# A change to a kernel

A Trainium2 kernel in Tile. Each change is traced through the code before it is run; then its result is given, and at the end why.

## The inputs

From the reference program:

~~~python
D_MODEL = 1024
BATCH = 1
SEQ = 256
DEPTH = 2
NORM_EPS = 1e-6
ROPE_THETA = 500000.0
A_HEADS = 4
A_HEAD_DIM = 64
A_WIDTH = A_HEADS * A_HEAD_DIM
A_DECAY_LORA = 64
A_ICLR_LORA = 64
A_GATE_LORA = 160
A_GN_EPS = 64e-5
A_SIZES = (A_WIDTH, A_WIDTH, A_WIDTH, A_DECAY_LORA, A_ICLR_LORA, A_GATE_LORA)
A_PROJ = sum(A_SIZES)
B_HEADS = 4
B_HEAD_DIM = 64
B_WIDTH = B_HEADS * B_HEAD_DIM
B_ROT_DIM = B_HEAD_DIM // 4
B_PATTERNS = ((128, 1), (512, 4), (2048, 16))
B_BLOCK = 128
B_PROJ = 3 * B_WIDTH
C_HEADS = 4
C_NOPE_DIM = 128
C_ROPE_DIM = 64
C_V_DIM = 128
C_Q_LORA = 256
C_KV_LORA = 128
C_WIDTH = C_HEADS * C_V_DIM
C_Q_BLOCK = 128
C_PROJ = C_Q_LORA + C_KV_LORA + C_ROPE_DIM
MIX_WIDTH = A_WIDTH + B_WIDTH + C_WIDTH
P_TOTAL = A_PROJ + B_PROJ + C_PROJ
D_FF = ((8 * D_MODEL + 767) // 768) * 256
GRID_W = 64
CTX_LEN = 256
N_MIXERS = 2
N_HEADS = 8
N_KV_HEADS = 2
HEAD_DIM = D_MODEL // N_HEADS
KV_REP = N_HEADS // N_KV_HEADS
Q_BLOCK = 128
WINDOW = 128
RMS_EPS = 1e-6
def setup_inputs(seed=0):
    out = dict(first_inputs(seed))
    for name, value in second_inputs(seed + 1).items():
        if name != "x":
            out[name + "_2"] = value
    return out
def setup_inputs(seed=0):
    import zlib
    import numpy as np
    out = dict(_drawn_inputs(seed))
    spreads = {}
    factors = {'a_decay_up': 4.263,
     'a_k_k': 5.293,
     'a_k_a': 4.251,
     'a_ln_w': 4.844,
     'a_ln_b': 4.436,
     'c_q_norm_g': 7.952,
     'c_kv_norm_g': 6.126,
     'norm1_gain_2': 8.0,
     'norm2_gain_2': 4.331,
     'q_norm_gain_2': 8.0,
     'k_norm_gain_2': 8.0,
     'attn_sinks_2': 8.0}
    for name, (base, spread) in spreads.items():
        noise = np.random.default_rng([zlib.crc32(name.encode()), seed]).standard_normal(out[name].shape)
        drawn = base * np.exp(spread * noise) if base else spread * noise
        out[name] = __import__('jax').numpy.asarray(drawn.astype(out[name].dtype))
    for name, factor in factors.items():
        out[name] = (out[name] * factor).astype(out[name].dtype)
    return out
~~~

## The kernel

This version passes the check below. Parts that the changes do not touch are left out, as marked.

~~~python
import itertools
import math
from contextlib import ExitStack, contextmanager
import numpy as np
import concourse.bass as bass
import concourse.tile as tile
from concourse import mybir
F32 = mybir.dt.float32
F32R = mybir.dt.float32r
BF16 = mybir.dt.bfloat16
F16 = mybir.dt.float16
I32 = mybir.dt.int32
# ... lines 13 to 15 left out
AX = mybir.AxisListType
PSUM = bass.MemoryType.PSUM
P = 128
D = 1024
S = 256
KD = D // P
L = 2
DFF = 2816
KF = DFF // P
EPS = 1e-6
# ... lines 26 to 40 left out
        self.parts = {}
    def start(self, group):
        self.g = group
        self.parts[group] = ([], [])
    def add(self, name, a, mask=False):
# ... lines 46 to 70 left out
    same = (s // CH) == (t // CH)
# ... lines 72 to 75 left out
        low = ((s // (2 * h)) == (t // (2 * h))) & ((s // h) % 2 == 1) & ((t // h) % 2 == 0)
# ... lines 77 to 106 left out
        self.ctx = ctx
        self.a = aps
        self.flip = 0
    def pool(self, name, bufs=1, space=None):
        kw = {} if space is None else {"space": space}
        return self.ctx.enter_context(self.tc.tile_pool(name=name, bufs=bufs, **kw))
# ... lines 113 to 118 left out
        self.ident = self.c("ident")
# ... lines 120 to 125 left out
    def rank(self, p):
        q = self.tc.cur_priority
        self.tc.cur_priority = p
        yield
        self.tc.cur_priority = q
# ... lines 131 to 137 left out
    def c(self, name):
        g, kind, o, n = CONSTS.where[name]
        return self.calls[g, kind][:, o : o + n]
    def split(self, src, hi, lo, eng="s", eng2="v"):
        nc = self.nc
        if eng == "s":
            nc.scalar.activation(hi, src, AF.Copy)
        else:
            nc.vector.tensor_copy(hi, src)
        e = nc.vector if eng2 == "v" else nc.gpsimd
        e.tensor_tensor(lo, src, hi.bitcast(F32), op=ALU.subtract)
    def mm3(self, out, a, b, start, stop):
        mm = self.nc.tensor.matmul
        if len(a) == 1:
            mm(out, a[0], b[0], start=start, stop=stop)
            return
        mm(out, a[0], b[0], start=start, stop=False)
        mm(out, a[0], b[1], start=False, stop=False)
        mm(out, a[1], b[0], start=False, stop=stop)
    def evac(self, out, in_, scale=None):
        self.flip ^= 1
        if not self.flip:
            self.nc.scalar.activation(out, in_, AF.Copy, scale=1.0 if scale is None else scale)
        elif scale is None:
            self.nc.vector.tensor_copy(out, in_)
        else:
            self.nc.vector.tensor_scalar(out, in_, scale, None, op0=ALU.mult)
    def rsqrt(self, pool, v, tag):
        nc = self.nc
        shape = list(v.shape)
# ... lines 168 to 177 left out
        for _ in range(1 if few else 3):
# ... lines 179 to 182 left out
    def gate_row(self, row, l, o, f, col, tile, psum):
        src = tile([P, 4, P], "gate_c")
        self.nc.vector.tensor_copy(src, self.mod[l][:, o + 4 * f : o + 4 * f + 4, col].unsqueeze(2).to_broadcast([P, 4, P]))
        ps = psum("gate_p")
        for j in range(4):
            self.nc.tensor.transpose(ps[:, j * P : (j + 1) * P], src[:, j], self.ident)
        self.evac(row, ps)
        return row
# ... lines 191 to 199 left out
def part(pair, *idx):
    return tuple(t[(slice(None),) + idx] for t in pair)
# ... lines 202 to 204 left out
class Sized:
    def __init__(self, pool, classes, own={}):
        self.pool = pool
        self.classes = classes
        self.own = own
    def tile(self, shape, dtype, tag=None, name=None, bufs=None):
        n = 2 if dtype == BF16 else 4
        for d in shape[1:]:
            n *= d
        for size, count in self.classes:
            if n <= size:
                return self.own.get(size, self.pool).tile(shape, dtype, tag=f"z{size}", name=name, bufs=count, padded_shape=None)
        raise ValueError(name)
    def pair(self, shape, name):
        return self.tile(shape, F32R, name=name + "_hi"), self.tile(shape, F32R, name=name + "_lo")
class Weights:
    def __init__(self, net, pool, raw, dma, split=2, low="v"):
        self.n, self.pool, self.raw, self.dma, self.bufs = net, pool, raw, dma, split
        self.low, self.i = low, 0
    def plain(self, src, kk, ncol, name="w"):
        w = self.pool.tile([P, kk, ncol], F32, tag="raw", name=name, bufs=self.raw)
        self.dma.dma_start(w, src)
        return w
    def load(self, src, kk, ncol, name="w"):
# ... lines 229 to 231 left out
        hi = self.pool.tile([P, kk, ncol], F32R, tag="hi", name=name + "_hi", bufs=self.bufs)
        lo = self.pool.tile([P, kk, ncol], F32R, tag="lo", name=name + "_lo", bufs=self.bufs)
        self.i += 1
        self.n.split(w, hi, lo, eng2=self.low[self.i % len(self.low)])
        return hi, lo
class First:
# ... lines 238 to 241 left out
        self.xp = xp
    @contextmanager
    def scope(self, name, zones, nw, banks, low="gv", split=2):
        tc = self.n.tc
        with ExitStack() as ctx:
            self.banks = banks
            self.pp = ctx.enter_context(tc.tile_pool(name=name + "p", bufs=1, space=PSUM))
            self.w = Weights(self.n, ctx.enter_context(tc.tile_pool(name=name + "w", bufs=1, reuse_waits="tile")), nw, self.nc.sync, split, low)
            self.cpool = ctx.enter_context(tc.tile_pool(name=name + "c", bufs=1, reuse_waits="tile"))
            self.zones = {z: Sized(ctx.enter_context(tc.tile_pool(name=name + z, bufs=1, reuse_waits="tile")), c) for z, c in zones.items()}
# ... lines 252 to 255 left out
    def psum(self, name="fps"):
        return self.pp.tile([P, 512], F32, tag=self.bank, name=name, bufs=self.banks[self.bank])
    def t(self, shape, name, dt=F32, bufs=None):
        return self.z.tile(shape, dt, tag=name, name=name, bufs=bufs)
# ... lines 260 to 290 left out
        c2 = float(np.float32(np.round((2 * math.pi - c1) * 2 ** 23) / 2 ** 23))
        c3 = float(np.float32(2 * math.pi - c1 - c2))
# ... lines 293 to 308 left out
        shape = [P, 2, nh, half]
        cb = cos.unsqueeze(2).to_broadcast(shape)
        sb = sin.unsqueeze(2).to_broadcast(shape)
# ... lines 312 to 320 left out
        ss = self.t([P, 2], "nss")
# ... lines 322 to 332 left out
        hT = self.zones["x"].pair([P, KD, S], name)
# ... lines 334 to 349 left out
        ps = self.psum()
        for b in range(2):
            nc.tensor.transpose(ps[:, b * P : (b + 1) * P], rr[:, b], n.ident)
        row = self.t([P, S], "nrow")
# ... lines 354 to 360 left out
    def mixers(self, l, x):
        nc, n, a = self.nc, self.n, self.a
        self.at("m", "w")
        hT, r = self.norm_T(x, self.vcol("attn_norm_g", l, 8), "hT", False)
        self.normed = n.last
        wv = a["w_in"][l].rearrange("(k p) c -> p k c", p=P)
        X, M = self.zones["x"], self.zones["m"]
# ... lines 368 to 383 left out
        row = self.token_row(r)
# ... lines 385 to 405 left out
        for _ in ml:
# ... lines 407 to 410 left out
        pss = []
# ... lines 412 to 414 left out
        for i, k0 in enumerate((4, 6, 2, 0)):
# ... lines 416 to 424 left out
    def ffn(self, l, x, after=None):
        nc, n, a = self.nc, self.n, self.a
        hT, _ = self.norm_T(x, self.vcol("ffn_norm_g", l, 8), "hT2")
# ... lines 428 to 442 left out
        pss = [self.psum(f"pd{i}") for i in range(4)]
# ... lines 444 to 461 left out
    def rwkv(self, l, pf, mix):
        nc, n, a = self.nc, self.n, self.a
        t = self.t
        V, A = nc.vector, nc.scalar
# ... lines 466 to 476 left out
        sq = t([P, 2, S], "r_sq")
# ... lines 478 to 518 left out
        V.tensor_scalar(al, al, 0.5, 0.5, op0=ALU.mult, op1=ALU.add)
        V.tensor_scalar(th, th, -0.5 * E05, -0.5 * E05, op0=ALU.mult, op1=ALU.add)
        w = t([P, 2, S], "r_w")
        V.tensor_scalar(w, th, EXPC[5], None, op0=ALU.mult)
# ... lines 523 to 532 left out
        V.scalar_tensor_tensor(Pc, w, 1.0, E, op0=ALU.add, op1=ALU.mult)
# ... lines 534 to 538 left out
        V.scalar_tensor_tensor(k2, k2, 1.0, k, op0=ALU.add, op1=ALU.mult)
# ... lines 540 to 545 left out
        V.tensor_tensor(kh, k2, rP, op=ALU.mult)
        V.tensor_tensor(bh, bb, rP, op=ALU.mult)
# ... lines 548 to 557 left out
        def block(b, out):
# ... lines 559 to 627 left out
            M = self.z.tile([P, 4, P], F32, tag="r_M", name="r_M")
# ... lines 629 to 695 left out
        V.tensor_tensor(yc, yf, pmn, op=ALU.subtract)
# ... lines 697 to 703 left out
        V.tensor_tensor(yT, yT, bo, op=ALU.add)
        V.tensor_tensor(yT, yT, gT, op=ALU.mult)
# ... lines 706 to 739 left out
        for c2 in range(2):
# ... lines 741 to 764 left out
        ps = self.psum("bo")
# ... lines 766 to 780 left out
        ss = self.z.tile([P, 4], F32, tag="css", name="css")
# ... lines 782 to 785 left out
        nc.vector.tensor_scalar(ss, ss, EPS, None, op0=ALU.add)
# ... lines 787 to 800 left out
        for c2 in range(2):
# ... lines 802 to 817 left out
        qn = self.t([P, 4, S], "c_qn")
# ... lines 819 to 842 left out
        qr = self.t([P, 2, 4, 64], "c_qr")
# ... lines 844 to 847 left out
        ps = self.psum()
# ... lines 849 to 854 left out
        scale = float(192 ** -0.5)
# ... lines 856 to 884 left out
class Second:
    def __init__(self, net, z, w, mm, tp=None, dma=None):
# ... lines 887 to 891 left out
        self.mm = mm
        self.tp = tp or mm
        self.dma = dma or net.nc.sync
        self.po = self.mm
    def psum(self, name="sps"):
        return self.mm[0].tile([P, 512], F32, tag=self.mm[1], name=name)
    def psumt(self, name="stp"):
        return self.tp[0].tile([P, 512], F32, tag=self.tp[1], name=name)
    def t(self, shape, name, dt=F32):
        return self.z.tile(shape, dt, name=name)
# ... lines 902 to 904 left out
        sc = pool.tile([P, KD, 32], F32, name="silu_c")
        nc.vector.memset(sc, 0.0)
        th = pool.tile([P, 16], F32, name="silu_t")
        nc.scalar.activation(th, cc, AF.Tanh, scale=0.5)
# ... lines 909 to 912 left out
    def attn_consts(self, l, pool, full=True):
        n, nc, a = self.n, self.nc, self.a
        if full:
            n.load_consts("attn", pool)
            self.ident16 = pool.tile([P, P], BF16, name="ident16")
            nc.vector.tensor_copy(self.ident16, n.ident)
        self.qkg = pool.tile([P, 2, P], F32, name="qkg")
        self.dma.dma_start(self.qkg[:, 0], a["q_norm_gain_2"][l : l + 1, :].to_broadcast([P, P]))
        self.dma.dma_start(self.qkg[:, 1], a["k_norm_gain_2"][l : l + 1, :].to_broadcast([P, P]))
        if full:
            self.sink = pool.tile([P, 8], F32, name="sink")
            self.dma.dma_start(self.sink, a["attn_sinks_2"][0:1, :].to_broadcast([P, 8]))
# ... lines 925 to 950 left out
    def modulated(self, xn, l, which, col, name, hT, each=None, scale=None):
# ... lines 952 to 972 left out
    def norm_mod(self, x, l, which, col, name, hT=None, each=None, keep=True):
        n, nc = self.n, self.nc
        ss = self.t([P, 2, 2], name + "s")
        for f in range(2):
            for b in range(2):
                fs = slice(f * 512, (f + 1) * 512)
                nc.scalar.activation(self.t([P, 512], name + "q"), x[:, b, fs], AF.Square, accum_out=ss[:, f, b : b + 1])
        v = self.t([P, 2], name + "v")
        nc.vector.tensor_tensor(v, ss[:, 0], ss[:, 1], op=ALU.add)
        nc.vector.tensor_scalar(v, v, 1.0 / D, EPS, op0=ALU.mult, op1=ALU.add)
        xn = self.t([P, 2, D], name + "n") if keep else x
        self.scaled(xn, x, n.rsqrt(self.z, v, "nr"))
        if hT is None:
            hT = self.z.pair([P, KD, S], name) if self.w is None or self.w.bufs else (self.t([P, KD, S], name),)
        return self.modulated(xn, l, which, col, name, hT, each)
    def final_norm(self, x, name, gcol, gains):
        n, nc = self.n, self.nc
        V, G = nc.vector, nc.gpsimd
        xn = self.t([P, 2, D], name + "n")
        junk = self.t([P, 2, 512], name + "j")
        ss = self.t([P, 4, 2], name + "s")
        for b in range(2):
            for f in range(2):
                fs = slice(f * 512, (f + 1) * 512)
# ... lines 997 to 1004 left out
        V.tensor_tensor(v2, v2, r1, op=ALU.mult)
        V.tensor_tensor(v2, v2, r1, op=ALU.mult)
        V.tensor_scalar(v2, v2, 1.0 / D, EPS, op0=ALU.mult, op1=ALU.add)
        r2 = n.rsqrt(self.z, v2, "ns")
        V.tensor_tensor(r2, r2, r1, op=ALU.mult)
        gs = self.t([P, KD], name + "g")
        V.tensor_tensor(gs, gcol, n.mod[0][:, 8:16, 0], op=ALU.mult)
        self.scaled(xn, x, r2)
        hT = self.modulated(xn, 0, 1, 0, name, self.z.pair([P, KD, S], name), scale=gs)
# ... lines 1014 to 1067 stand in the diff
        nk = nkb * P
        oT = self.z.pair([P, 8, S], "oT")
        per = 512 // nk
        def probs(h):
            g = h // 4
            pT = self.t([P, nkb, S], "pTh")
            for b0 in range(0, 2, per):
# ... lines 1075 to 1082 left out
                src = ps.rearrange("p (b k) -> p b k", b=per)
# ... lines 1084 to 1131 left out
    def scores(self, hT, l, sc):
        n, nc = self.n, self.nc
        V = nc.vector
        self.sub_keys(l)
        for g in range(8):
# ... lines 1137 to 1143 left out
            pss = self.psumt()
            for b in range(2):
                for j in range(2):
                    nc.tensor.matmul(pss[:, b * 256 + j * P : b * 256 + (j + 1) * P], q[:, j * S + b * P : j * S + (b + 1) * P],
                                     self.skT[:, j], start=True, stop=True)
# ... lines 1149 to 1161 stand in the diff
                s = sc[b][:, j]
                V.max(out=v16[:, j, 0:8], in_=s)
# ... lines 1164 to 1169 left out
            for h0 in range(0, 8, 4):
                hs = slice(h0, h0 + 4)
# ... lines 1172 to 1185 left out
            for half, dst in ((0, i1o), (1, i2o)):
# ... lines 1187 to 1196 left out
                for h0 in range(0, 8, 4):
                    hs, js = slice(h0, h0 + 4), slice(16 * h0, 16 * h0 + 64)
# ... lines 1199 to 1201 left out
                    V.tensor_reduce(dst[:, b, js], eqf[:, js], axis=AX.X, op=ALU.add)
            e = self.t([P, 8, 16], "ge")
            V.tensor_tensor(e, top, top[:, :, 0:1].to_broadcast([P, 8, 16]), op=ALU.subtract)
            nc.scalar.activation(e, e, AF.Exp)
            zz = self.t([P, 8], "gz")
# ... lines 1207 to 1213 stand in the diff
        u = self.t(shape, name + "u")
        V.tensor_tensor(u, x, x, op=ALU.mult)
        V.tensor_scalar(u, u, 0.044715, 1.0, op0=ALU.mult, op1=ALU.add)
        V.tensor_tensor(u, u, x, op=ALU.mult)
        nc.scalar.activation(u, u, AF.Tanh, scale=float(math.sqrt(2.0 / math.pi)))
        V.scalar_tensor_tensor(u, u, 1.0, x, op0=ALU.add, op1=ALU.mult)
        return u
# ... lines 1221 to 1251 stand in the diff
                    nc.gpsimd.tensor_tensor(u, u, hm, op=ALU.mult)
                    nc.scalar.activation(u, u, AF.Copy, accum_out=o)
# ... lines 1254 to 1266 stand in the diff
            nc.scalar.activation(wTs[b], ps[:, 0:P], AF.Copy)
        def v_rows(b):
            pv = [self.psum("pv") for _ in range(2)]
            for tk in range(P):
# ... lines 1271 to 1277 stand in the diff
                    nc.tensor.matmul(pv[hf][32 * q : 32 * q + 32, :], wz[:, 32 - c : 64 - c], vg[:, hf * 512 : (hf + 1) * 512],
# ... lines 1279 to 1287 stand in the diff
            nc.vector.memset(w, 0.0)
        steps = [v_rows(0), u_rows(1)]
        while steps:
            steps = [s for s in steps if next(s, True) is None]
            yield
        yield from v_rows(1)
    def rows_of(self, rows):
        n, nc = self.n, self.nc
        def each(i, h):
            ps = self.psumt()
            for b in range(2):
                for j in range(2):
                    nc.tensor.transpose(ps[:, (2 * b + j) * P : (2 * b + j + 1) * P], h[:, j, b * P : (b + 1) * P], n.ident)
# ... lines 1301 to 1316 stand in the diff
    def __init__(self, net, ctx, x, h, l, col, parts, banks, raw):
        tc = net.tc
        self.n, self.nc, self.a = net, net.nc, net.a
        self.x, self.l, self.col = x, l, col
# ... lines 1321 to 1333 stand in the diff
    def mesh(main, *sides):
        gen, n = main
        done = [0] * len(sides)
        for i in range(n):
            next(gen)
            for j, (side, m) in enumerate(sides):
                while done[j] * n < (i + 1) * m:
                    next(side)
                    done[j] += 1
    def u_part(self, f, A):
# ... lines 1344 to 1354 stand in the diff
        for i in range(H):
            if i + 1 < H:
                ahead.append(split(i + 1))
            uh, ul = ahead.pop(0)
# ... lines 1359 to 1371 left out
        V = nc.vector
# ... lines 1373 to 1375 left out
        for o, src in ((0, i1), (1, i2), (2, g)):
# ... lines 1377 to 1388 left out
        V = nc.vector
# ... lines 1390 to 1404 left out
    def v_start(self):
        self.acc = [self.psum(f"acc{i}") for i in range(4)]
    def v_part(self, f, W, starts, stops):
        nc, n, H = self.nc, self.n, self.parts[f]
        vv = self.a["peer_v_2"][self.l].rearrange("(p j) d -> p j d", j=P)
# ... lines 1410 to 1416 stand in the diff
            nc.scalar.activation(vh, v, AF.Copy)
            nc.gpsimd.tensor_tensor(vl[:, 0:512], v[:, 0:512], vh[:, 0:512].bitcast(F32), op=ALU.subtract)
            nc.vector.tensor_tensor(vl[:, 512:], v[:, 512:], vh[:, 512:].bitcast(F32), op=ALU.subtract)
# ... lines 1420 to 1426 left out
            for b in range(2):
                bs = slice(b * P, (b + 1) * P)
                for wh, wl, vh, vl, first, last in ready:
                    for x, y, s0, s1 in ((wh, vh, first, False), (wl, vh, False, False), (wh, vl, False, last)):
                        for hf in range(2):
                            nc.tensor.matmul(self.acc[2 * b + hf], x[:, bs], y[:, hf * 512 : (hf + 1) * 512], start=s0, stop=s1)
            ready = []
# ... lines 1434 to 1446 stand in the diff
                e = nc.vector
                e.tensor_tensor(self.x[:, b, fs], self.x[:, b, fs], m[:, fs], op=ALU.add)
                if out is not None:
                    (nc.sync, nc.scalar)[f].dma_start(out[0, b * P : (b + 1) * P, fs], self.x[:, b, fs])
# ... lines 1451 to 1455 left out
}
# ... lines 1457 to 1472 stand in the diff
        nc = tc.nc
        n = Net(tc, ctx, aps)
        n.setup()
        def pool(stack, name, bufs=1, side=None):
            kw = {} if side is None else {"side": side}
            return stack.enter_context(tc.tile_pool(name=name, bufs=bufs, reuse_waits="tile", **kw))
# ... lines 1479 to 1486 stand in the diff
        cside = ExitStack()
        cps = (bank(cside, "cps", 2, "right"), "c")
        keep = pool(cside, "ckeep", side="right")
        kc, vc = keep.tile([P, 2, S], F32, name="kc0"), keep.tile([P, 2, S], F32, name="vc0")
        fx = ExitStack()
# ... lines 1492 to 1494 left out
        with f.scope("m0", MIX_ZONES, 2, MIX_BANKS):
# ... lines 1496 to 1498 left out
            gcol = keep.tile([P, KD], F32, name="final_g")
            nc.vector.tensor_copy(gcol, f.v["final_norm_g"])
            f.mixers(0, x)
            with n.rank(f.projected), ExitStack() as c2:
                sb = ada_net(c2, 2)
# ... lines 1504 to 1522 stand in the diff
            rows = [z.tile([P, D], F32, name="rows") for b in range(2)]
            h2 = sb.norm_mod(xc, 0, 2, 1, "h2c", each=sb.rows_of(rows))
            for b in range(2):
# ... lines 1526 to 1549 stand in the diff
        tc.cur_priority += 20000
        def gather_on(count):
            with n.rank(at[0]), tc.issue_after(n.last.ins):
                for _ in itertools.islice(gather, count):
                    pass
                at[0] = tc.cur_priority
# ... lines 1556 to 1558 left out
        for l in range(L):
            last = l == L - 1
            with ExitStack() as cl:
                ci = cl.enter_context(ExitStack())
                sct = pool(ci, f"s_sc{l}", side="right")
                sc = [sct.tile([P, 16, P], F32, name=f"sc{b}") for b in range(2)]
                hp = pool(cl, f"s_h{l}")
                h2 = tuple(hp.tile([P, KD, S], F32R, name=f"h2_{i}") for i in ("hi", "lo"))
                if not last:
                    raw = pool(cl, "d_r0")
                with ExitStack() as c2, n.rank(tc.cur_priority if l else ahead):
                    mm = (bank(c2, "amm", 3), "m")
                    tp = (bank(c2, "atp", 3 if last else 2), "t")
                    zp = pool(c2, "a_zp", side="right")
                    kv = pool(c2, "a_kv", side="right")
# ... lines 1574 to 1580 stand in the diff
                        nc.gpsimd.tensor_copy(kT[:, :, 0:S], kc)
                        nc.gpsimd.tensor_copy(vt[:, 0:2], vc)
# ... lines 1583 to 1605 stand in the diff
                ab = [pool(cl, f"d_A{l}0").tile([P, parts[0], S], F32, name="d_A")]
                with ExitStack() as c3:
                    sb = Second(n, Sized(pool(c3, "r_z", side="right"), TOPK_CLASSES), None, (de.pp, "d"))
# ... lines 1609 to 1628 stand in the diff
                de.v_start()
                if last:
# ... lines 1631 to 1642 stand in the diff
PLAIN = ["x", "positions", "w_in", "a_decay_up", "a_iclr_up", "a_gate_up", "c_w_uq", "c_w_ukv", "w_out", "ffn_w_down",
# ... lines 1644 to 1678 left out
~~~

## The check

Each version is built for the chip and then run in the instruction-level simulator with its race detector on. The run must end, and the outputs must be finite and agree with the reference within bounds. A version can fail by a data race, a semaphore race, a deadlock, NaN or inf, wrong values, a read of memory that it has not written, or a refusal by the build. The simulator fills memory that was never written with NaN and refuses most reads of bytes that still belong to an earlier tile. Tile gives a tile its slot at its first write; tiles of one tag take their slots in the order in which the code first writes them, while other ready work may be reordered; a deadlock over slots is found when the kernel is built. The race detector takes semaphore waits and drains, with what follows from them, as order. Queue order serves between TensorE's matmuls and transposes, except in the row-tile case below; on another engine it does not order a compute instruction's write after an earlier compute instruction's read, whatever the distance. It also counts as data races, when nothing orders them, two engines on one PSUM bank and 32-partition quadrant, reads included; two matmuls from different row tiles of one tiling mode into one bank and quadrant; and two Pool instructions in which different Q7 cores both read or both write the same 16 partitions, the cores being counted from each operand's start partition. A wait on an engine's compute instruction covers its earlier compute instructions. Most reads of SBUF or PSUM bytes last written under another tensor's name are refused, padding included.

## Change 1, to the kernel above

~~~diff
--- before.py
+++ after.py
@@ -1014,54 +1014,58 @@
         for b in range(2):
             V.scalar_tensor_tensor(x[:, b], x[:, b], r1[:, b : b + 1], gains[0], op0=ALU.mult, op1=ALU.mult)
         return hT
-    def qkv(self, hT, l, rope, need_q, kT, vt, kb0):
+    def qkv(self, hT, l, rope, kT, vt, kb0, groups=(2, 0, 1), qT=None, other=None):
         n, nc = self.n, self.nc
         wv = self.a["w_qkv_2"][l].rearrange("(k p) c -> p k c", p=P)
-        qT = self.t([P, 8, S], "qT") if need_q else None
-        for g in (2, 0, 1) if need_q else (2,):
-            pss = [self.psum() for _ in range(2)]
+        for g in groups:
+            streams = [(hT, [self.psum() for _ in range(2)], rope, kb0)]
+            if other is not None:
+                streams.append((other, [self.psumt() for _ in range(2)], False, 0))
             for k0 in range(0, KD, 2):
                 w = self.w.load(wv[:, k0 : k0 + 2, g * 512 : (g + 1) * 512], 2, 512, "wqkv")
+                for h, pss, _, _ in streams:
+                    for b in range(2):
+                        for k in range(2):
+                            n.mm3(pss[b], part(h, k0 + k, slice(b * P, (b + 1) * P)), part(w, k), k0 + k == 0, k0 + k == KD - 1)
+            for _, pss, rot, at in streams:
                 for b in range(2):
-                    for k in range(2):
-                        n.mm3(pss[b], part(hT, k0 + k, slice(b * P, (b + 1) * P)), part(w, k), k0 + k == 0, k0 + k == KD - 1)
-            nh = 4 if g < 2 else 2
-            gain = self.qkg[:, 0 if g < 2 else 1]
-            for b in range(2):
-                ps = pss[b]
-                if g == 2:
-                    n.evac(vt[:, kb0 + b], ps[:, 256:512])
-                sq = self.t([P, nh * P], "qsq")
-                nc.scalar.activation(sq, ps[:, : nh * P], AF.Square)
-                v = self.t([P, nh], "qv")
-                nc.vector.tensor_reduce(v, sq.rearrange("p (h d) -> p h d", h=nh), axis=AX.X, op=ALU.add)
-                nc.vector.tensor_scalar(v, v, 1.0 / 128, EPS, op0=ALU.mult, op1=ALU.add)
-                r = n.rsqrt(self.z, v, "qr")
-                qn = self.t([P, nh, 2, 2, 32], "qn")
-                qf = qn.rearrange("p h x y d -> p h (x y d)")
-                for i in range(nh):
-                    nc.vector.scalar_tensor_tensor(qf[:, i], ps[:, i * P : (i + 1) * P], r[:, i : i + 1], gain, op0=ALU.mult, op1=ALU.mult)
-                if rope:
-                    qo = self.t([P, nh, 2, 2, 32], "qo")
-                    cb, sb = (n.c(x).rearrange("p (b x d) -> p b x d", b=2, x=2)[:, b].unsqueeze(1).to_broadcast([P, nh, 2, 32])
-                              for x in ("axc", "axs"))
-                    x1, x2 = qn[:, :, :, 0], qn[:, :, :, 1]
-                    for o, f1, f2, op in ((0, cb, sb, ALU.subtract), (1, sb, cb, ALU.add)):
-                        e = nc.gpsimd if o else nc.vector
-                        m1, m2 = self.t([P, nh, 2, 32], "rm1"), self.t([P, nh, 2, 32], "rm2")
-                        e.tensor_tensor(m1, x1, f1, op=ALU.mult)
-                        e.tensor_tensor(m2, x2, f2, op=ALU.mult)
-                        e.tensor_tensor(qo[:, :, :, o], m1, m2, op=op)
-                    qf = qo.rearrange("p h x y d -> p h (x y d)")
-                pt = self.psumt()
-                for h in range(nh):
-                    nc.tensor.transpose(pt[:, h * P : (h + 1) * P], qf[:, h], n.ident)
-                src = pt[:, : nh * P].rearrange("p (h s) -> p h s", h=nh)
-                if g < 2:
-                    n.evac(qT[:, 4 * g : 4 * g + 4, b * P : (b + 1) * P], src)
-                else:
-                    n.evac(kT[:, :, (kb0 + b) * P : (kb0 + b + 1) * P], src)
-        return qT
+                    self.heads(g, b, pss[b], rot, qT, kT, vt, at)
+    def heads(self, g, b, ps, rope, qT, kT, vt, kb0):
+        n, nc = self.n, self.nc
+        nh = 4 if g < 2 else 2
+        gain = self.qkg[:, 0 if g < 2 else 1]
+        if g == 2:
+            n.evac(vt[:, kb0 + b], ps[:, 256:512])
+        sq = self.t([P, nh * P], "qsq")
+        nc.scalar.activation(sq, ps[:, : nh * P], AF.Square)
+        v = self.t([P, nh], "qv")
+        nc.vector.tensor_reduce(v, sq.rearrange("p (h d) -> p h d", h=nh), axis=AX.X, op=ALU.add)
+        nc.vector.tensor_scalar(v, v, 1.0 / 128, EPS, op0=ALU.mult, op1=ALU.add)
+        r = n.rsqrt(self.z, v, "qr")
+        qn = self.t([P, nh, 2, 2, 32], "qn")
+        qf = qn.rearrange("p h x y d -> p h (x y d)")
+        for i in range(nh):
+            self.last_dve = nc.vector.scalar_tensor_tensor(qf[:, i], ps[:, i * P : (i + 1) * P], r[:, i : i + 1], gain, op0=ALU.mult, op1=ALU.mult)
+        if rope:
+            qo = self.t([P, nh, 2, 2, 32], "qo")
+            cb, sb = (n.c(x).rearrange("p (b x d) -> p b x d", b=2, x=2)[:, b].unsqueeze(1).to_broadcast([P, nh, 2, 32])
+                      for x in ("axc", "axs"))
+            x1, x2 = qn[:, :, :, 0], qn[:, :, :, 1]
+            for o, f1, f2, op in ((0, cb, sb, ALU.subtract), (1, sb, cb, ALU.add)):
+                e = nc.gpsimd if o else nc.vector
+                m1, m2 = self.t([P, nh, 2, 32], "rm1"), self.t([P, nh, 2, 32], "rm2")
+                e.tensor_tensor(m1, x1, f1, op=ALU.mult)
+                e.tensor_tensor(m2, x2, f2, op=ALU.mult)
+                e.tensor_tensor(qo[:, :, :, o], m1, m2, op=op)
+            qf = qo.rearrange("p h x y d -> p h (x y d)")
+        pt = self.psumt()
+        for h in range(nh):
+            nc.tensor.transpose(pt[:, h * P : (h + 1) * P], qf[:, h], n.ident)
+        src = pt[:, : nh * P].rearrange("p (h s) -> p h s", h=nh)
+        if g < 2:
+            n.evac(qT[:, 4 * g : 4 * g + 4, b * P : (b + 1) * P], src)
+        else:
+            n.evac(kT[:, :, (kb0 + b) * P : (kb0 + b + 1) * P], src)
     def attention(self, qT, kT, vt, k0, nkb, masked, sink):
         n, nc = self.n, self.nc
         scale = float(P ** -0.5)
@@ -1149,13 +1153,17 @@
             for b in range(2):
                 n.evac(sc[b][:, 2 * g : 2 * g + 2].rearrange("p j k -> p (j k)"), pss[:, b * 256 : (b + 1) * 256])
     def route(self, sc, go=None):
-        n, nc = self.n, self.nc
-        V, G = nc.vector, nc.gpsimd
         i1o = self.t([P, 2, P], "i1o")
         i2o = self.t([P, 2, P], "i2o")
         if go is None:
             go = self.t([P, 2, P], "go")
         for b in range(2):
+            self.route_block(b, sc, i1o, i2o, go)
+        return i1o, i2o, go
+    def route_block(self, b, sc, i1o, i2o, go):
+        n, nc = self.n, self.nc
+        V, G = nc.vector, nc.gpsimd
+        if True:
             v16 = self.t([P, 16, 16], "v16")
             i16 = self.t([P, 16, 16], "i16", U32)
             for j in range(16):
@@ -1207,7 +1215,6 @@
             V.tensor_reduce(zz, e, axis=AX.X, op=ALU.add)
             V.reciprocal(zz, zz)
             V.tensor_tensor(go[:, b].rearrange("p (h j) -> p h j", h=8), e, zz.unsqueeze(2).to_broadcast([P, 8, 16]), op=ALU.mult)
-        return i1o, i2o, go
     def gelu(self, x, shape, name):
         n, nc = self.n, self.nc
         V = nc.vector
@@ -1221,31 +1228,30 @@
     def peer_slots(self, sc, l, pool):
         n, nc = self.n, self.nc
         g = pool.tile([P, 2, P], F32, name="slot_g")
-        ei = pool.tile([P, 2, P], I32, name="slot_e")
-        eT = pool.tile([P, 2, P], I32, name="slot_eT")
-        i1, i2, _ = self.route(sc, g)
-        ef = self.t([P, 2, P], "ef")
-        nc.vector.scalar_tensor_tensor(ef, i1, 128.0, i2, op0=ALU.mult, op1=ALU.add)
-        if l:
-            nc.vector.tensor_scalar(ef, ef, float(l * 16384), None, op0=ALU.add)
-        nc.vector.tensor_copy(ei, ef)
-        ps = self.psumt()
+        i1, i2, ef = (self.t([P, 2, P], name) for name in ("i1o", "i2o", "ef"))
         for b in range(2):
-            nc.tensor.transpose(ps[:, b * P : (b + 1) * P], ef[:, b], n.ident)
-        nc.vector.tensor_copy(eT.rearrange("p b t -> p (b t)"), ps[:, 0:S])
-        return ei, eT, g
-    def peer_gather(self, slots, rows, out, gp):
+            ei = pool.tile([P, P], I32, name=f"slot_e{b}")
+            eT = pool.tile([P, P], I32, name=f"slot_eT{b}")
+            self.route_block(b, sc, i1, i2, g)
+            nc.vector.scalar_tensor_tensor(ef[:, b], i1[:, b], 128.0, i2[:, b], op0=ALU.mult, op1=ALU.add)
+            if l:
+                nc.vector.tensor_scalar(ef[:, b], ef[:, b], float(l * 16384), None, op0=ALU.add)
+            nc.vector.tensor_copy(ei, ef[:, b])
+            ps = self.psumt()
+            nc.tensor.transpose(ps[:, 0:P], ef[:, b], n.ident)
+            nc.vector.tensor_copy(eT, ps[:, 0:P])
+            yield ei, eT, g
+    def peer_gather(self, slots, rows, out, gp, act0, hm0):
         n, nc = self.n, self.nc
-        ei, eT, g = slots
         ut = self.a["peer_u_2"].rearrange("l e d -> (l e) d")
         vt = self.a["peer_v_2"].rearrange("l e d -> (l e) d")
-        zs, wTs = [], {}
+        zs, wTs, self.ends = [], {}, []
         def row(j, name):
             return gp[j % len(gp)].tile([P, D], F32, tag="g", name=name)
         def u_rows(b):
-            hm = self.t([P, D], "hm")
+            hm = self.t([P, D], "hm") if b else hm0
             nc.gpsimd.dma_start(hm, rows[b])
-            act = self.t([P, P], "act")
+            act = self.t([P, P], "act") if b else act0
             def dot(j, u):
                 o = act[:, j : j + 1]
                 if j < EARLY if b == 0 and j < EARLY + GATHERS else j % POOL_DOTS == 0:
@@ -1254,13 +1260,16 @@
                 else:
                     nc.vector.tensor_tensor_reduce(out=u, in0=u, in1=hm, scale=1.0, scalar=0.0, op0=ALU.mult, op1=ALU.add, accum_out=o)
             for j in range(P):
+                if b == 0 and j == SOON:
+                    hm = self.t([P, D], "hm")
+                    nc.gpsimd.dma_start(hm, rows[b])
                 u = row(j, "ug")
-                nc.gpsimd.indirect_dma_start(out=u, out_offset=None, in_=ut, in_offset=bass.IndirectOffsetOnAxis(ap=ei[:, b, j : j + 1], axis=0))
+                nc.gpsimd.indirect_dma_start(out=u, out_offset=None, in_=ut, in_offset=bass.IndirectOffsetOnAxis(ap=slots[b][0][:, j : j + 1], axis=0))
                 dot(j, u)
                 yield
             gl = self.gelu(act, [P, P], "ga")
             w = self.t([P, P], "gw_")
-            nc.vector.scalar_tensor_tensor(w, gl, 0.5, g[:, b], op0=ALU.mult, op1=ALU.mult)
+            nc.vector.scalar_tensor_tensor(w, gl, 0.5, slots[b][2][:, b], op0=ALU.mult, op1=ALU.mult)
             ps = self.psumt()
             nc.tensor.transpose(ps[:, 0:P], w, n.ident)
             wTs[b] = self.t([P, P], "wT")
@@ -1271,7 +1280,7 @@
                 tok = 32 * (tk % 4) + tk // 4
                 q, c = tok // 32, tok % 32
                 vg = row(tk, "vg")
-                nc.gpsimd.indirect_dma_start(out=vg, out_offset=None, in_=vt, in_offset=bass.IndirectOffsetOnAxis(ap=eT[:, b, tok : tok + 1], axis=0))
+                nc.gpsimd.indirect_dma_start(out=vg, out_offset=None, in_=vt, in_offset=bass.IndirectOffsetOnAxis(ap=slots[b][1][:, tok : tok + 1], axis=0))
                 wz = zs[tk % len(zs)]
                 nc.vector.tensor_copy(wz[:, 32:33], wTs[b][:, tok : tok + 1])
                 for hf in range(2):
@@ -1279,9 +1288,19 @@
                                      start=c == 0, stop=c == 31, tile_position=(0, 32 * q))
                 yield
             om = row(0, "gom")
+            x, gate, normed = out
+            ss, v = self.t([P, 2], "xss"), self.t([P, 1], "xv")
             for hf in range(2):
-                n.evac(om[:, hf * 512 : (hf + 1) * 512], pv[hf])
-            nc.sync.dma_start(out[b], om)
+                hs = slice(hf * 512, (hf + 1) * 512)
+                self.ends.append(nc.vector.tensor_tensor(om[:, hs], pv[hf], gate[:, hs], op=ALU.mult))
+                nc.vector.tensor_tensor(x[:, b, hs], x[:, b, hs], om[:, hs], op=ALU.add)
+                nc.scalar.activation(om[:, hs], x[:, b, hs], AF.Square, accum_out=ss[:, hf : hf + 1])
+            nc.vector.tensor_tensor(v, ss[:, 0:1], ss[:, 1:2], op=ALU.add)
+            nc.vector.tensor_scalar(v, v, 1.0 / D, EPS, op0=ALU.mult, op1=ALU.add)
+            r = n.rsqrt(self.z, v, "xr")
+            nc.scalar.activation(x[:, b, 0:512], x[:, b, 0:512], AF.Copy, scale=r)
+            nc.vector.tensor_scalar(x[:, b, 512:], x[:, b, 512:], r, None, op0=ALU.mult)
+            nc.sync.dma_start(normed[b], x[:, b])
         yield from u_rows(0)
         zs += [self.t([P, 64], f"zw{i}") for i in range(6)]
         for w in zs:
@@ -1301,16 +1320,6 @@
             for b in range(2):
                 n.evac(rows[b][:, i * 256 : (i + 1) * 256], ps[:, b * 256 : (b + 1) * 256])
         return each
-    def add_rows(self, src, x, l, col):
-        n, nc = self.n, self.nc
-        for f in range(2):
-            fs = slice(f * 512, (f + 1) * 512)
-            row = n.gate_row(self.t([P, 512], "gate"), l, 40, f, col, self.t, self.psumt)
-            for b in range(2):
-                m = self.t([P, 512], "rows")
-                nc.sync.dma_start(m, src[b][:, fs])
-                nc.vector.tensor_tensor(m, m, row, op=ALU.mult)
-                nc.vector.tensor_tensor(x[:, b, fs], x[:, b, fs], m, op=ALU.add)
 class Dense:
     T = 8
     GS = 32768.0
@@ -1321,13 +1330,21 @@
         self.hh, self.hl = h
         self.pw, self.pr = None, raw
         self.parts = parts
+        self.low = ((2, 2, 4, 4), (4, 4))[l]
         self.first = [sum(parts[:i]) for i in range(len(parts))]
         self.pa = ctx.enter_context(tc.tile_pool(name=f"d_a{l}", bufs=1, reuse_waits="tile"))
-        self.pu = ctx.enter_context(tc.tile_pool(name=f"d_u{l}", bufs=2, reuse_waits="tile"))
+        self.i = 0
+        self.pr2 = None if l else ctx.enter_context(tc.tile_pool(name=f"d_s{l}", bufs=RAWS, reuse_waits="tile"))
+        self.pu = ctx.enter_context(tc.tile_pool(name=f"d_u{l}", bufs=2 if l else SPLITS, reuse_waits="tile"))
         self.po = ctx.enter_context(tc.tile_pool(name=f"d_o{l}", bufs=2, reuse_waits="tile"))
         self.pp = ctx.enter_context(tc.tile_pool(name=f"d_p{l}", bufs=banks, space=PSUM, reuse_waits="tile"))
     def psum(self, name):
         return self.pp.tile([P, 512], F32, tag="d", name=name)
+    def raw(self, shape, name):
+        self.i += 1
+        if self.pr2 is not None and self.i % 5 in (1, 3):
+            return self.pr2.tile(shape, F32, tag="raw", name=name)
+        return self.pr.tile(shape, F32, tag="raw", name=name, bufs=3)
     def split(self, *args):
         self.n.split(*args)
     @staticmethod
@@ -1344,11 +1361,15 @@
         nc, n, H = self.nc, self.n, self.parts[f]
         cols = self.a["u_columns"][self.l]
         def split(i):
-            u = self.pr.tile([P, KD, P], F32, tag="raw", name="u_raw", bufs=3)
+            u = self.raw([P, KD, P], "u_raw")
             nc.sync.dma_start(u, cols[self.first[f] + i])
             uh = self.pu.tile([P, KD, P], F32R, tag="hi", name="u_hi")
             ul = self.pu.tile([P, KD, P], F32R, tag="lo", name="u_lo")
-            self.split(u, uh, ul)
+            q = self.low[f]
+            nc.scalar.activation(uh, u, AF.Copy)
+            for e, o, m in ((nc.gpsimd, 0, q), (nc.vector, q, KD)):
+                if o < m:
+                    e.tensor_tensor(ul[:, o:m], u[:, o:m], uh[:, o:m].bitcast(F32), op=ALU.subtract)
             return uh, ul
         ahead = [split(0)]
         pa = None
@@ -1410,7 +1431,7 @@
         ready = []
         for i in range(H):
             i2 = self.first[f] + i
-            v = self.pr.tile([P, D], F32, tag="raw", name="v_raw", bufs=3)
+            v = self.raw([P, D], "v_raw")
             nc.sync.dma_start(v, vv[:, i2])
             vh = self.pu.tile([P, D], F32R, tag="hi", name="v_hi")
             vl = self.pu.tile([P, D], F32R, tag="lo", name="v_lo")
@@ -1434,13 +1455,15 @@
             yield
     def gate(self):
         self.row = self.pa.tile([P, D], F32, name="gate")
+        self.gate_rows(self.row, self.col)
+    def gate_rows(self, row, col):
         for f in range(2):
-            self.n.gate_row(self.row[:, f * 512 : (f + 1) * 512], self.l, 40, f, self.col,
+            self.n.gate_row(row[:, f * 512 : (f + 1) * 512], self.l, 40, f, col,
                             lambda shape, name: self.po.tile(shape, F32, tag="o1", name=name), self.psum)
     def finish(self, out=None):
         nc = self.nc
         for b in range(2):
-            m = self.pr.tile([P, D], F32, tag="raw", name="gated", bufs=3)
+            m = self.raw([P, D], "gated")
             for f in range(2):
                 fs = slice(f * 512, (f + 1) * 512)
                 nc.vector.tensor_tensor(m[:, fs], self.acc[2 * b + f], self.row[:, fs], op=ALU.mult)
@@ -1457,16 +1480,19 @@
 MIX_BANKS = {"w": 2, "m": 2, "r": 2}
 FFN_ZONES = {"z": ((256, 8), (1024, 6), (4096, 2)), "x": ((8192, 2), (22528, 1))}
 CTX_CLASSES = ((32, 24), (256, 2), (1024, 7), (2048, 5), (4096, 2), (8192, 3))
+SOON = 12
+SPLITS = 3
+RAWS = 3
+END = True
 EARLY = 60
 GATHERS = 60
 MORE = 56
 POOL_DOTS = 3
-GATHER_CLASSES = ((256, 7), (512, 7), (4096, 1))
+GATHER_CLASSES = ((32, 8), (256, 6), (512, 6), (4096, 1))
 ATTN_CLASSES = (
     ((32, 24), (256, 8), (1024, 8), (2048, 4), (4096, 3), (8192, 4)),
-    ((32, 48), (256, 8), (1024, 8), (2048, 10), (4096, 6), (8192, 4)),
+    ((32, 48), (256, 8), (1024, 8), (2048, 10), (4096, 6), (8192, 6)),
 )
-KV_CLASSES = ((32, 8), (256, 4), (1024, 3), (2048, 3), (8192, 1))
 TOPK_CLASSES = ((256, 2), (512, 7), (1024, 6))
 def build(tc, aps, out):
     with ExitStack() as ctx:
@@ -1479,8 +1505,8 @@
         def bank(stack, name, bufs, side=None):
             kw = {} if side is None else {"side": side}
             return stack.enter_context(tc.tile_pool(name=name, bufs=bufs, space=PSUM, **kw))
-        crows, cout, cstate = (tc.dram_tile([2, P, D], F32, name=f"d_{i}") for i in ("crows", "cout", "cstate"))
-        ckv = tc.dram_tile([2, P, 2, S], F32, name="d_ckv")
+        crows, cstate, cnorm = (tc.dram_tile([2, P, D], F32, name=f"d_{i}") for i in ("crows", "cstate", "cnorm"))
+        cout = []
         def ada_net(stack, bufs):
             w = Weights(n, pool(stack, "ada_w", side="right"), bufs, nc.scalar)
             return Second(n, Sized(pool(stack, "ada_z", side="right"), ((1024, 1),)), w, cps, dma=nc.scalar)
@@ -1504,19 +1530,21 @@
                 Second.vectors(n, keep)
                 sb.ada(0)
         tside = cside.enter_context(ExitStack())
+        zg, xp = (pool(tside, name, side="right") for name in ("ctx_g", "ctx_c"))
         cs = pool(tside, "ctx_s", side="right")
         sc = [cs.tile([P, 16, P], F32, name=f"csc{b}") for b in range(2)]
         zt = Sized(pool(tside, "ctx_t", side="right"), TOPK_CLASSES)
         with ExitStack() as c2:
             cp2 = (bank(c2, "cps2", 2, "right"), "c")
-            xc = pool(c2, "ctx_c", side="right").tile([P, 2, D], F32, name="xc")
+            xc = xp.tile([P, 2, D], F32, tag="xc", name="xc")
             nc.scalar.dma_start(xc, aps["ctx_2"].rearrange("o (b p) d -> p (o b) d", p=P))
             ac = pool(c2, "ctx_a", side="right")
-            z = Sized(pool(c2, "ctx_z", side="right"), CTX_CLASSES)
+            z = Sized(pool(c2, "ctx_z", side="right"), CTX_CLASSES, {4096: zg})
             sb = Second(n, z, Weights(n, pool(c2, "ctx_w", side="right"), 2, nc.scalar), cps, cp2, nc.scalar)
             sb.attn_consts(0, ac, False)
             hc = sb.norm_mod(xc, 0, 1, 1, "hc")
-            qc = sb.qkv(hc, 0, False, True, kc, vc, 0)
+            qc = sb.t([P, 8, S], "qT")
+            sb.qkv(hc, 0, False, kc, vc, 0, qT=qc)
             oc = sb.attention(qc, kc, vc, 0, 2, False, False)
             sb.project_o(oc, xc, 0, 1)
             nc.scalar.dma_start(cstate.rearrange("b p d -> p b d"), xc)
@@ -1526,24 +1554,30 @@
                 nc.scalar.dma_start(crows[b], rows[b])
             sb.scores(h2, 0, sc)
             with n.rank(tc.cur_priority + 25000):
-                slots = Second(n, zt, None, cps).peer_slots(sc, 0, keep)
+                routed = Second(n, zt, None, cps).peer_slots(sc, 0, keep)
+                slots = [next(routed)]
+                gs, gp = Second(n, z, None, cps), [z]
+                gather = gs.peer_gather(slots, crows, cout, gp, keep.tile([P, P], F32, name="act0"), xp.tile([P, 2, D], F32, tag="xc", name="hm0")[:, 0])
+                for _ in itertools.islice(gather, SOON):
+                    pass
+                slots.append(next(routed))
             with f.scope("f0", FFN_ZONES, 2, {"w": 4}):
                 f.ffn(0, x)
         tside.close()
         gside = cside.enter_context(ExitStack())
-        gp = [pool(gside, "g_g0", 2, side="right")]
+        gp[:] = [pool(gside, "g_g0", 2, side="right")]
         gu = pool(gside, "g_u", side="right")
-        gs = Second(n, Sized(gu, ((512, 1), (4096, 1))), None, cps)
-        gather = gs.peer_gather(slots, crows, cout, gp)
+        gs.z = Sized(gu, ((512, 1), (4096, 1)))
         with f.scope("m1", MIX_ZONES, 2, MIX_BANKS):
             n.load_consts("first", f.cpool)
             f.mixers(1, x)
             with n.rank(f.projected), ExitStack() as c2:
                 ada_net(c2, 2).ada(1)
             with n.rank(f.projected + 3000), tc.issue_after(f.normed.ins):
-                for _ in itertools.islice(gather, EARLY):
+                for _ in itertools.islice(gather, EARLY - SOON):
                     pass
-        gp.append(pool(gside, "g_g1", 2, side="right"))
+        g1 = pool(gside, "g_g1", 3, side="right")
+        gp += [g1, gp[0], g1, g1]
         gs.z = Sized(pool(gside, "g_z", side="right"), GATHER_CLASSES, {4096: gu})
         ahead = tc.cur_priority
         at = [ahead + 10000]
@@ -1574,7 +1608,7 @@
                     kT, vt = kv.tile([P, 2, 512], F32, name="kT"), kv.tile([P, 4, 256], F32, name="vt")
                     ac = pool(c2, "a_c", side="right")
                     z = Sized(pool(c2, "a_z", side="right"), ATTN_CLASSES[l], {4096: zp})
-                    sb = Second(n, z, Weights(n, pool(c2, "a_w", side="right"), 6 if last else 5, nc.sync, 4 if last else 3), mm, tp)
+                    sb = Second(n, z, Weights(n, pool(c2, "a_w", side="right"), 4 if last else 4, nc.sync, 4 if last else 3), mm, tp)
                     sb.po = (bank(c2, "apo", 2 if last else 1), "p")
                     sb.attn_consts(l, ac)
                     if l == 0:
@@ -1583,23 +1617,27 @@
                         gains = [z.tile([P, D], F32, name="final_g") for _ in range(2)]
                         nc.sync.dma_start(gains[0], aps["final_norm_g"].rearrange("(o d) -> o d", o=1).to_broadcast([P, D]))
                         nc.vector.tensor_tensor(gains[1], gains[0], gains[0], op=ALU.mult)
-                    else:
-                        nc.sync.dma_start(kT[:, :, 0:S], ckv[0])
-                        nc.sync.dma_start(vt[:, 0:2], ckv[1])
-                    if l == 0:
                         h = sb.final_norm(x, "hx", gcol, gains)
+                        q = sb.t([P, 8, S], "qT")
+                        sb.qkv(h, l, True, kT, vt, 2, qT=q)
+                        gather_on(MORE)
                     else:
                         h = sb.norm_mod(x, l, 1, 0, "hx")
-                    q = sb.qkv(h, l, True, True, kT, vt, 2)
-                    if l == 0:
-                        gather_on(MORE)
+                        q = sb.t([P, 8, S], "qT")
+                        sb.qkv(h, l, True, kT, vt, 2, (0,), q)
+                        for i in gs.ends[2:] if END else ():
+                            tc.add_manual_dep(i.ins, sb.last_dve.ins.name, mybir.DependencyInfo(mybir.DependencyClass.NoSync, mybir.DependencyReason.DATA), reason="behind")
+                        xc = sb.t([P, 2, D], "xc")
+                        for b in range(2):
+                            nc.sync.dma_start(xc[:, b], cnorm[b])
+                        hc = sb.modulated(xc, l, 1, 1, "hc", z.pair([P, KD, S], "hc"))
+                        sb.qkv(h, l, True, kT, vt, 2, (2,), other=hc)
+                        sb.qkv(h, l, True, kT, vt, 2, (1,), q)
                     o = sb.attention(q, kT, vt, 0, 4, l % 2 == 1, l % 2 == 1)
                     sb.project_o(o, x, l, 0)
                     sb.norm_mod(x, l, 2, 0, "h2x", h2)
-                    if l == 0:
-                        gather_on(None)
                     sb.scores(h2, l, sc)
-                parts = (64, 64) if last else (43, 43, 42)
+                parts = (64, 64) if last else (32, 32, 32, 32)
                 if last:
                     raw = pool(cl, "d_r1")
                 de = Dense(n, cl, x, h2, l, 0, parts, 8 if last else 6, raw)
@@ -1609,20 +1647,15 @@
                     de.mesh((de.u_part(0, ab[0]), parts[0]))
                     de.set_route(*sb.route(sc))
                 ci.close()
+                ab.append(pool(cl, f"d_A{l}1").tile([P, parts[0], S], F32, name="d_A"))
                 if l == 0:
-                    gside.close()
-                    with ExitStack() as c3, n.rank(ahead):
-                        z = Sized(pool(c3, "k_z", side="right"), KV_CLASSES)
-                        sb = Second(n, z, Weights(n, pool(c3, "k_w", side="right"), 2, nc.sync, 0), cps)
-                        sb.attn_consts(1, pool(c3, "k_c", side="right"), False)
-                        xc = pool(c3, "k_ct", side="right").tile([P, 2, D], F32, name="xc")
+                    kx = pool(cl, "k_x", side="right")
+                    xc, row = kx.tile([P, 2, D], F32, name="xc"), kx.tile([P, D], F32, name="gate")
+                    with n.rank(ahead):
                         nc.sync.dma_start(xc, cstate.rearrange("b p d -> p b d"))
-                        sb.add_rows(cout, xc, 0, 1)
-                        hc = sb.norm_mod(xc, 1, 1, 1, "hc", keep=False)
-                        sb.qkv(hc, 1, False, False, kc, vc, 0)
-                        nc.sync.dma_start(ckv[0], kc)
-                        nc.sync.dma_start(ckv[1], vc)
-                ab.append(pool(cl, f"d_A{l}1").tile([P, parts[0], S], F32, name="d_A"))
+                        de.gate_rows(row, 1)
+                    cout += [xc, row, cnorm]
+                    gather_on(None)
                 nw = S // de.T
                 de.gate()
                 de.mesh((de.u_part(1, ab[1]), parts[1]), (de.w_part(0, ab[0]), nw))
@@ -1631,12 +1664,12 @@
                     de.mesh((de.v_part(0, ab[0], True, False), parts[0]), (de.w_part(1, ab[1]), nw))
                     de.mesh((de.v_part(1, ab[1], False, True), parts[1]))
                 else:
-                    de.mesh((de.v_part(0, ab[0], True, True), parts[0]), (de.w_part(1, ab[1]), nw))
-                    de.finish()
+                    de.mesh((de.v_part(0, ab[0], True, False), parts[0]), (de.w_part(1, ab[1]), nw))
                     de.mesh((de.u_part(2, ab[0]), parts[2]))
-                    de.v_start()
-                    de.mesh((de.v_part(1, ab[1], True, False), parts[1]), (de.w_part(2, ab[0]), nw))
-                    de.mesh((de.v_part(2, ab[0], False, True), parts[2]))
+                    de.mesh((de.v_part(1, ab[1], False, False), parts[1]), (de.w_part(2, ab[0]), nw))
+                    de.mesh((de.u_part(3, ab[1]), parts[3]))
+                    de.mesh((de.v_part(2, ab[0], False, False), parts[2]), (de.w_part(3, ab[1]), nw))
+                    de.mesh((de.v_part(3, ab[1], False, True), parts[3]))
                 de.finish(out if last else None)
             if l == 0:
                 cside.close()
~~~

### Trace

1. The hunks in order.
- `qkv`/`heads`: takes `groups` and a second stream `other` on 2 `psumt` banks; records `last_dve`.
- `route_block`: split out per block.
- `peer_slots`: a generator; per-block `slot_e{b}`, `slot_eT{b}` in `keep`; `i1`, `i2`, `ef` in `zt`.
- `peer_gather`: `hm0`, `act0`; new `hm` at j=12; the `v_rows` tail gates, adds, normalises and stores to `cnorm`; `self.ends`.
- `add_rows` removed.
- `Dense`: pool `pr2` (3 × 4 KiB), `pu` 3 buffers at l=0, low part split between Pool and DVE, `gate_rows`.
- Constants: `GATHER_CLASSES` (32,8),(256,6),(512,6); six 8192 slots at layer 1.
- `build`: pools `zg`, `xp`; 12 early gathers; `g1` with 3 buffers; manual edge on `gs.ends[2:]`; context K/V computed in layer 1; parts 4 × 32; pool `kx`; `gside` lives until `cside.close()`.

2. Early gathers. Is `hm0` read after `xp` closes? `islice(gather, SOON)` runs j=0..11 and stops at the yield. j=12 runs after `gs.z = Sized(gu, ...)` and takes a fresh `hm` from `gu`. `hm0` shares tag `xc` (1 slot) and waits for the last reader of `xc`, the `h2c` norm, which needs no gather. Only `[:, 0]` is written and read. The `ug` rows share the two 4096 slots of `zg` with `rows`, which the DMA to `crows` frees. Closed.

3. Is `cout` unpacked while empty? 12 + 48 + 56 steps are printed, and lines 1556 to 1558 are left out (`GATHERS` is 60). The total of 176 is below the 256 yields that precede the tail of `v_rows(0)`. `cout += [xc, row, cnorm]` stands before `gather_on(None)`, so the list is filled in time.

4. Slot counts.
- `zt` 1024 class: `i1`, `i2`, `ef` live across block 1, with `v16` and `i16`: 5 of 6. The rest of the block is left out.
- `g_z`: six `zw` tiles fill (256,6); `xss` and `xv` go to the 32 class. 512 class, even if all of block 1's were live together with `wT0`: `wT0`, `act`, `gau`, `gw_`, `wT1`, 5 of 6.
- Layer 1, 8192 class: `h` pair, `q`, `xc`, `hc` pair, exactly 6. `oT` comes after `h` and `hc` are freed.
- PSUM at layer 1, group 2: 2 of 3 `amm`, 2 of 3 `atp`; the third `atp` bank is enough for the four `pt` tiles, each freed by its `evac`. 3+3+2 = 8 banks; layer 0 dense 6 + 2 = 8.
No count overflows.

5. Values and operands. `om = pv*gate` has one PSUM input on DVE, legal. `x += om`, squares accumulate into `ss`, and `r` scales both halves, matching the first half of `norm_mod`; `modulated(xc, l, 1, 1, ...)` supplies the second. `other` carries `rope=False`, `kb0=0`, so it writes `kT[:, :, 0:256]` and `vt[:, 0:2]`, which the removed `ckv` DMAs wrote. `cnorm[b]` is written under its own name before the layer-1 loads. `acc` opens at part 0 and stops at part 3; `u_part(2)` and `u_part(3)` use the 2 banks left of 6. `low` gives Pool `ul[:, 0:q]` and DVE `ul[:, q:8]`, SBUF only, all 8 rows covered. The arithmetic holds.

6. Space. Dense phase of layer 0, with both `ab` tiles open: `ab` −22 KiB, `pr2` +12, `pu` +8, `kx` +12, gather pools kept +29: about +39 KiB. Layer 1: +16 − 8 KiB. The totals cannot be formed from the printed lines.

7. The manual edge. `tc.add_manual_dep(i.ins, sb.last_dve.ins.name, ..., reason="behind")` takes the form of `issue_after`: the edge runs from the instruction that queues behind to the one it follows. `ends[2:]` are the two `om[:, hs] = pv[hf] * gate` products of `v_rows(1)`. `last_dve` is the last `qn` write of layer 1, group 0, b=1. So the tail of the context gather is placed behind layer-1 work, although its pools close at `cside.close()` before layer 1 opens its own. Does `last_dve` need bytes that the tail still holds?

8. Right-side layout in bytes, counted from where `cside` starts, pools stacked in opening order.
- Old: `keep` K = 4096 (`kc`, `vc`) + 32 + 1024 (`slot_g`) + 2048 (four index tiles) + 512 (`act0`) = 7712, plus `silu_c` 1024 and `silu_t` 64 if lines 905 to 908 belong to `vectors(n, keep)`: 8800.
- Then `g_g0` 8192, `g_u` 4096 (its 512 tag is now unused), `g_g1` 12288, `g_z` 256 + 1536 + 3072 = 4864: 29440.
- `k_x` opens after `ci.close()`, 12288 bytes: it spans K+29440 to K+41728, that is up to 49440 at least, 50528 with the silu tiles.
- New, layer 1: `s_sc1` 16384, `a_zp` 6 × 4096 = 24576, `a_kv` 8192; `a_c` starts at 49152.
`a_c` therefore overlaps the far end of `k_x` by 288 to 1376 bytes or more.

9. Which tiles meet there? `a_c` receives, in order, the attention constants, `ident16`, `qkg` (1024 bytes), `sink` (32 bytes). The order of tiles inside a pool is not printed, so both ends are tried.
- Last tags nearest the start: `sink`, then `qkg`, land on `xc`. `last_dve` reads `gain = self.qkg[:, 0]`.
- First tags nearest: the constants land on `row`. `qo` of b=0 reads products of `axc`/`axs` and shares the 2048 tag with `qn` of b=1, which is first written after it. This end is harmless only if a mask tile alone lies there.
Both `xc` and `row` are released only after `ends[2:]`: `gate[:, hs]` is their input, and `x[:, b, hs] += om` follows them. The chain is: write of `qkg` waits for release of the `k_x` tile, which waits for `ends[2:]`, which queue behind `last_dve`, which reads `qkg`. That is a cycle.

10. Other overlaps. `om` in `g_g0` lies wholly or mostly under `sc`, which is first written by `scores`. `cps` is the right-hand pair of banks and `apo`, opened last, serves attention. `kT`, `vt` are untouched in group 0. These close; 4096-class use inside `modulated` is left out.

11. Weighing. Counts, values and operands close. The open fault is the cycle of step 9, which the build would find on any schedule, ahead of anything in the simulator. It rests on printed sizes, on stacked placement and on the edge's direction. A pass remains possible if only a late-read tile lies in the overlap; a space refusal is less likely. The forecast is a deadlock at build.

Verdict before the run: it deadlocks (chance of passing: 37 in 100).

### Result

The version deadlocked.

~~~text
DeadlockException: Deadlock detected!
Tile sps_26194 (needed by I-26209, InstMatmult from kernel.py::154) is waiting for a slot of tag 'm' of pool 'amm' (bufs=3); all of that tag's slots are held by sps_26008, sps_26009, sps_26193.
Tile wqkv_hi_26419 (needed by I-26421, InstActivation from kernel.py::144) is waiting for a slot of tag 'hi' of pool 'a_w' (bufs=4); all of that tag's slots are held by wqkv_hi_26199, wqkv_hi_26229, wqkv_hi_26259, wqkv_hi_26289.
Tile wo_26940 (needed by I-26941, InstDMACopy from kernel.py::226) is waiting for a slot of tag 'raw' of pool 'a_w' (bufs=4); all of that tag's slots are held by wqkv_26417, wqkv_26435, wqkv_26453, wqkv_26471.
If the tiles on a line above must be live at the same time, raise bufs= for their tag or give some of them another tag.
  line 1708, in kernel: with tile.TileContext(nc, schedule_with_timeline_sim=True) as tc:
~~~

## Trying a fix

Step 9 found this cycle. Of its two ends the `qkg` one fits: `sps_26008` and `sps_26009`, layer 1's group 0, stay held in `amm`, so `sps_26194` of group 2 waits. The edge needs a target that reads nothing from `a_c`.

~~~diff
--- before.py
+++ after.py
@@ -146,5 +146,5 @@
             nc.vector.tensor_copy(hi, src)
         e = nc.vector if eng2 == "v" else nc.gpsimd
-        e.tensor_tensor(lo, src, hi.bitcast(F32), op=ALU.subtract)
+        self.last_dve = e.tensor_tensor(lo, src, hi.bitcast(F32), op=ALU.subtract)
     def mm3(self, out, a, b, start, stop):
         mm = self.nc.tensor.matmul
@@ -1046,5 +1046,5 @@
         qf = qn.rearrange("p h x y d -> p h (x y d)")
         for i in range(nh):
-            self.last_dve = nc.vector.scalar_tensor_tensor(qf[:, i], ps[:, i * P : (i + 1) * P], r[:, i : i + 1], gain, op0=ALU.mult, op1=ALU.mult)
+            nc.vector.scalar_tensor_tensor(qf[:, i], ps[:, i * P : (i + 1) * P], r[:, i : i + 1], gain, op0=ALU.mult, op1=ALU.mult)
         if rope:
             qo = self.t([P, nh, 2, 2, 32], "qo")
@@ -1627,5 +1627,5 @@
                         sb.qkv(h, l, True, kT, vt, 2, (0,), q)
                         for i in gs.ends[2:] if END else ():
-                            tc.add_manual_dep(i.ins, sb.last_dve.ins.name, mybir.DependencyInfo(mybir.DependencyClass.NoSync, mybir.DependencyReason.DATA), reason="behind")
+                            tc.add_manual_dep(i.ins, n.last_dve.ins.name, mybir.DependencyInfo(mybir.DependencyClass.NoSync, mybir.DependencyReason.DATA), reason="behind")
                         xc = sb.t([P, 2, D], "xc")
                         for b in range(2):
~~~

The edge now targets the last weight split of group 0, a Vector instruction. Group 2 already holds all four `hi` slots, so group 0's splits ran without `ends[2:]`. The tail can then free `k_x` and `qkg` can load. No space or count changes. The risks are that the edge runs the other way in a left-out rule, or that a later slot or value fault was hidden behind this one. Chance of passing: 70 in 100.

The patched version passed the check.

The run confirms that with the new target the build ends and the values hold; the patched version was not run on a chip. It cures the fault. It does not show that `qkg` is the tile that meets `k_x`: that was inferred from an unprinted tile order, and the group of the message's tiles from their numbers. The message names neither the edge nor a tile of `a_c` or `k_x`; the patch, which moves only the edge's target, shows that the old target was part of the cycle. Given up is the tail's place behind group 0's `heads`. If the pools are stacked as step 8 takes them to be, the byte overlap stays, and writes into it still wait for the tail.

## Why change 1 failed

The rule that decides the case comes from the check and the printed lines: bytes that are used again wait for the last access of the earlier tile. An ordering edge may therefore not place that last access behind an instruction that needs the new tile. A NoSync edge adds no semaphore, but the build has to honour it as order.

Before the change no such edge existed. The context keys and values were computed in layer 0 and stored to `ckv`, so no later work held the gather's tail back.

More `bufs`, as the message suggests, would likely not help (not run): the held banks are a consequence of the stall.

The Trainium skill, PSUM — Partial Sum Buffer, states that VectorE's queue is strict FIFO.

On a chip. The build stops while the instructions are being ordered, so no program exists and nothing reaches a chip.

The trace in hindsight. Steps 7 to 9 decided it: the edge's direction, the byte sums and the cycle. The sums recount: 7712 or 8800, 29440, 49152, overlap 288 to 1376.

The refusal was not for space. The patched version changes no pool and passes, so step 6's totals fit, and step 4's counts and step 5's values hold in it too. The deadlock settles step 11's doubt that only a late-read tile lay in the overlap. Which tile of `a_c` meets which tile of `k_x` stays unnamed.

Step 3 rested on left-out lines for its 60 gathers, step 4 on the unprinted body of `route_block`, steps 8 to 10 on a guessed stacked placement and an unprinted size of `keep`, step 9 on unprinted tile order.

To carry over. When a manual edge queues an instruction behind later work, check whether any tile that this work needs takes bytes that the delayed instruction still holds, be it a slot of the same tag or a newer pool over a closed one. For pools, add up the byte ranges of the old and the new ones.
